# A change to a kernel

A Trainium2 kernel in raw Bass. Each change is traced through the code before it is run; then its result is given, and at the end why.

## The inputs

From the reference program:

~~~python
D_MODEL = 1024
BATCH = 1
SEQ = 2048
DEPTH = 1
MEM_LEN = 256
N_MIXERS = 2
CHUNK = 64
NORM_EPS = 1e-6
GLA_HEADS = 4
GLA_DK = (D_MODEL // 2) // GLA_HEADS
GLA_DV = D_MODEL // GLA_HEADS
GLA_GATE_RANK = 16
GLA_TAU = 16.0
HGRN_EXPAND = 128
HGRN_HEADS = D_MODEL // HGRN_EXPAND
HGRN_DF = HGRN_EXPAND
HGRN_FDIM = HGRN_HEADS * HGRN_DF
HGRN_DI = D_MODEL // HGRN_HEADS
XA_HEADS = 4
XA_DH = 128
XA_DIM = XA_HEADS * XA_DH
MLP_HIDDEN = 4 * D_MODEL
MIX_OUT_DIM = D_MODEL + XA_DIM
GLA_SPLITS = (GLA_HEADS * GLA_DK, GLA_HEADS * GLA_DK, GLA_HEADS * GLA_DV, GLA_GATE_RANK, D_MODEL, XA_DIM)
HGRN_SPLITS = (HGRN_FDIM, HGRN_FDIM, D_MODEL, D_MODEL, XA_DIM)
GLA_IN_DIM = sum(GLA_SPLITS)
HGRN_IN_DIM = sum(HGRN_SPLITS)
kernel_name = "hybrid_gla_hgrn2_memxattn_sqrelu"
_drawn_inputs = setup_inputs
def setup_inputs(seed: int = 0) -> dict:
    key = jax.random.key(seed)
    ks = jax.random.split(key, 20)
    n_gla = len(range(0, DEPTH, N_MIXERS))
    n_hgrn = len(range(1, DEPTH, N_MIXERS))
    f32 = jnp.float32
    def w(k, shape, fan_in):
        return jax.random.normal(k, shape, f32) * (fan_in ** -0.5)
    def gain(k, shape):
        return 1.0 + 0.02 * jax.random.normal(k, shape, f32)
    return {
        "x": jax.random.normal(ks[0], (BATCH, SEQ, D_MODEL), f32),
        "mem": jax.random.normal(ks[1], (BATCH, MEM_LEN, D_MODEL), f32),
        "norm_mix": gain(ks[2], (DEPTH, D_MODEL)),
        "norm_mem": gain(ks[3], (DEPTH, D_MODEL)),
        "w_kv": w(ks[4], (DEPTH, D_MODEL, 2 * XA_DIM), D_MODEL),
        "w_out": w(ks[5], (DEPTH, MIX_OUT_DIM, D_MODEL), MIX_OUT_DIM),
        "norm_mlp": gain(ks[6], (DEPTH, D_MODEL)),
        "w_up": w(ks[7], (DEPTH, D_MODEL, MLP_HIDDEN), D_MODEL),
        "w_down": w(ks[8], (DEPTH, MLP_HIDDEN, D_MODEL), MLP_HIDDEN),
        "gla_w_in": w(ks[9], (n_gla, D_MODEL, GLA_IN_DIM), D_MODEL),
        "gla_w_gate2": w(ks[10], (n_gla, GLA_GATE_RANK, GLA_HEADS * GLA_DK), GLA_GATE_RANK),
        "gla_b_gate": 0.1 * jax.random.normal(ks[11], (n_gla, GLA_HEADS * GLA_DK), f32),
        "gla_out_gain": gain(ks[12], (n_gla, GLA_DV)),
        "hgrn_w_in": w(ks[13], (n_hgrn, D_MODEL, HGRN_IN_DIM), D_MODEL),
        "hgrn_lower_bounds": 0.1 * jax.random.normal(ks[14], (DEPTH, HGRN_FDIM), f32),
        "hgrn_out_gain": gain(ks[15], (n_hgrn, HGRN_DI)),
        "final_norm": gain(ks[16], (D_MODEL,)),
    }
def setup_inputs(seed=0):
    import zlib
    import numpy as np
    out = dict(_drawn_inputs(seed))
    spreads = {}
    factors = {'norm_mix': 2.81,
     'norm_mem': 8.0,
     'norm_mlp': 9.997,
     'gla_out_gain': 18.874,
     'final_norm': 8.103}
    for name, (base, spread) in spreads.items():
        noise = np.random.default_rng([zlib.crc32(name.encode()), seed]).standard_normal(out[name].shape)
        drawn = base * np.exp(spread * noise) if base else spread * noise
        out[name] = __import__('jax').numpy.asarray(drawn.astype(out[name].dtype))
    for name, factor in factors.items():
        out[name] = (out[name] * factor).astype(out[name].dtype)
    return out
~~~

## The kernel

This version passes the check below. Parts that the changes do not touch are left out, as marked.

~~~python
from contextlib import ExitStack
import numpy as np
import concourse.bass as bass
from concourse import mybir
F32 = mybir.dt.float32
F32R = mybir.dt.float32r
BF16 = mybir.dt.bfloat16
U8 = mybir.dt.uint8
ALU = mybir.AluOpType
ACT = mybir.ActivationFunctionType
AX_X = mybir.AxisListType.X
P = 128
D = 1024
KD = D // P
# ... lines 15 to 28 left out
HIDDEN = 4 * D
# ... lines 30 to 50 left out
FCOLS = CHUNK // KD
KG = 4
# ... lines 53 to 58 left out
OPERANDS = 7
A11, A12, A22, S1, S2, S3, S4 = range(OPERANDS)
B11, B21, B22, T1, T3, T4, T2 = range(7)
PRODUCTS = [("M1", A11, B11, (0, 0)), ("M5", S1, T1, (1, 1)), ("M6", S2, T2, (0, 1)), ("M3", S4, B22, (0, 1)),
            ("M7", S3, T3, (1, 1)), ("M2", A12, B21, (0, 0)), ("M4", A22, T4, (1, 0))]
OPERANDS_OF = {name: (a, b, quarter) for name, a, b, quarter in PRODUCTS}
BEGIN = ("M1", "M2", "M5")
SUMS = (S1, S2, S3, S4)
OUT_PIECES = [[("M1", "m", 0)], [("M5", "m", 0)], [("M1", "y", 0), ("M1", "y", 2)], [("M2", "m", 0), ("M2", "y", 0)],
              [("M2", "y", 2), ("M5", "y", 0)], [("M5", "y", 2), ("M6", "m", 0)], [("M6", "y", 0), ("M6", "y", 2)],
              [("M3", "m", 0), ("M3", "y", 0)], [("M3", "y", 2), ("M7", "m", 0)], [("M7", "y", 0), ("M7", "y", 2)],
              [("M4", "m", 0), ("M4", "y", 0)], [("M4", "y", 2)]]
OUT_BANKS = {"M1": 2, "M6": 2, "M7": 2, "M4": 2, "M5": 4, "M3": 4, "M2": 6}
ORDERED = {"M2": "M1", "M3": "M6", "M7": "M5"}
Y_PLACE = {S4: 0, S3: 1, S1: 2, S2: 3}
MEM_PLACE = {S1: 0, S2: 1, S3: 2, S4: 3}
Y_LOWS = [(0, 0), (1, 0), (0, 1), (1, 1), (2, 1), (3, 1)]
UPS = HIDDEN // FCOLS
MLPS = BLOCKS // 2
FIRST_UPS = 3
UP_ORDER = ("M1", "M2", "M6", "M5", "M7", "M3", "M4")
SPLIT_ORDER = ("M1", "M2", "M5", "M6", "M7", "M3", "M4")
UP_STEPS = [(c, name) for c in range(FIRST_UPS) for name in ("M1", "M2")]
UP_STEPS += [(c, name) for name in ("M5", "M6") for c in (2, 1, 0)]
UP_STEPS += [(c, name) for c in (2, 1, 0) for name in ("M7", "M3", "M4")]
UP_SPLITS = UP_STEPS + [(c, name) for c in range(FIRST_UPS, UPS) for name in SPLIT_ORDER]
UP_STEPS += [(c, name) for c in range(FIRST_UPS, UPS) for name in UP_ORDER]
UP_AT = {step: at for at, step in enumerate(UP_SPLITS)}
UP_DONE = [c for c, name in UP_STEPS if name == "M4"]
PART = CHUNK // KG
# ... lines 89 to 98 stand in the diff
DOWN_BANKS = {"M1": 0, "M6": 0, "M7": 0, "M4": 0, "M5": 4, "M3": 4, "M2": 4}
SQUARES_AT = {6 + t: (2, t) for t in range(TILES)}
SQUARES_AT.update({13 + t: (3, t) for t in range(TILES)})
ROWS_STEPS = {16: 2, 19: 3}
NEXT_H_AT = {20: (0, 1), 21: (2, 3), 22: (4, 5), 23: (6, 7)}
# ... lines 104 to 110 stand in the diff
STEPS = 2 * (C_OUT - C_V)
V_ORDER = ("M1", "M2", "M6", "M5", "M7", "M3", "M4")
V_CHUNKS = len(V_ORDER)
V_QUARTERS = (0, 4, 7, 11, 14, 18, 21, 25, 28)
V_BANKS = {"M1": 2, "M6": 2, "M7": 2, "M4": 2, "M2": 4, "M5": 4, "M3": 4}
V_KEPT = {"M2": "M1", "M3": "M6", "M7": "M5"}
V_ROWS = {(0, 0): "M2", (0, 1): "M3", (1, 0): "M4", (1, 1): "M7"}
# ... lines 118 to 120 left out
class Signal:
    def __init__(self, sem, before, per_phase, step=1):
        self.sem, self.before, self.step = sem, before, step
        self.per_phase = per_phase if isinstance(per_phase, list) else [per_phase] * BLOCKS
    def at(self, n, k):
        return self.sem, (self.before + sum(self.per_phase[:n]) + k + 1) * self.step
# ... lines 127 to 182 left out
        for pair in range(2):
# ... lines 184 to 206 left out
def output_uses(n):
# ... lines 208 to 214 left out
    yield from products("M1")
    yield from transposed((0, 0), (1, 0))
    yield from products("M5")
# ... lines 218 to 221 left out
    yield from products("M2")
    if not is_last(n):
        yield from state_uses("su", 3)
    yield from products("M6", "M3", "M7", "M4")
# ... lines 226 to 236 left out
def state_uses(what, c):
# ... lines 238 to 240 left out
    elif what == "su":
        for p in range(2):
            yield (p if last else 3 - p), ("su", c, p)
    elif what == "o":
# ... lines 245 to 248 left out
def up_bank(c, name):
    if name == "M2":
        return 3 if c == FIRST_UPS - 1 else 6 + c % 2
# ... lines 252 to 273 left out
EARLY = UseOrder(early_uses())
USES = []
# ... lines 276 to 312 left out
def build(nc, x, mem, norm_mix, norm_mem, w_kv, w_out, norm_mlp, w_up, w_down, w_in, w_gate2, b_gate,
          out_gain, final_norm, rung_masks, identity, scan_mask, x_columns, mem_columns, w_mix, w_out_mix, w_in_hi, w_in_lo,
          w_v_hi, w_v_lo, u_kept, h_kept, x_kept, out):
    with ExitStack() as ctx:
# ... lines 317 to 569 left out
        s_hi_ready = Signal(sem("s_hi_ready"), 0, len(S_ORDER))
        s_lo_ready = Signal(sem("s_lo_ready"), 0, len(S_LOW_ORDER))
        up_loaded = [Signal(sem(f"up_loaded{s}"), 0, sum(up_slot(c) == s for c in range(UPS)), 16) for s in range(3)]
        up_hi = Signal(sem("up_hi"), 0, len(UP_STEPS))
        up_lo = Signal(sem("up_lo"), 0, len(UP_STEPS))
        up_sum_ready = Signal(sem("up_sum_ready"), 0, len(UP_SUMS))
        relu_ready = Signal(sem("relu_ready"), 0, UPS)
        square_ready = Signal(sem("square_ready"), 0, UPS)
        u_sums_ready = Signal(sem("u_sums_ready"), 0, UPS)
        u_stored = Signal(sem("u_stored"), 0, UPS, 16)
        u_sums_stored = Signal(sem("u_sums_stored"), 0, UPS, 16)
# ... lines 581 to 590 left out
        def bank_count(phase, name, more):
            bank, index = USES[phase].place[name]
            ahead = sum(USES[before].count[bank] for before in range(phase))
# ... lines 594 to 612 left out
        def early_full(name):
            bank, index = EARLY.place[name]
            return bank_full[bank], index + 1
        def early_empty(name):
            bank, index = EARLY.place[name]
            return bank_read[bank], index
        def early_read(name):
            bank, index = EARLY.place[name]
# ... lines 621 to 707 left out
        def _(sp):
# ... lines 709 to 801 left out
            def half_mix_load(j):
                place, c, half = j % MIX_PLACES, j // 2, slice(j % 2 * 256, (j % 2 + 1) * 256)
                if j < 2:
                    sp.wait_ge(*up_hi.at(0, UP_AT[2, "M4"]))
                    sp.wait_ge(*up_lo.at(0, UP_AT[2, "M4"]))
# ... lines 807 to 844 left out
            def load_mixers(n):
                for i in range(1, layout(n).end):
# ... lines 847 to 854 left out
                    elif i < layout(n).out:
# ... lines 856 to 891 left out
            def load_up(m, c):
# ... lines 893 to 896 left out
                elif c == 2:
                    for pair in range(2):
                        sp.wait_ge(*full(2 * m + 1, ("out", "M7", pair)))
                else:
                    sp.wait_ge(*up_hi.at(m, UP_AT[up_ahead(c), "M4"]))
                    sp.wait_ge(*up_lo.at(m, UP_AT[up_ahead(c), "M4"]))
# ... lines 903 to 905 left out
            def store_u(m, c):
                sp.wait_ge(*square_ready.at(m, UP_DONE.index(c)))
                sp.dma_start(u_kept[:, 0:3, c, :], u[:, 0:3, :]).then_inc(u_stored.sem, 16)
            def store_u_sums(m, c):
                sp.wait_ge(*u_sums_ready.at(m, UP_DONE.index(c)))
                sp.dma_start(u_kept[:, 3:OPERANDS, c, :], u[:, 3:OPERANDS, :]).then_inc(u_sums_stored.sem, 16)
            def load_down(m, s):
                name, quarter = DOWN_STEPS[s]
                operand, slot = OPERANDS_OF[name][0], down_slot(s)
                if s < 2:
                    sp.wait_ge(*up_hi.at(m, UP_AT[UPS - 2 + s, "M4"]))
                    sp.wait_ge(*up_lo.at(m, UP_AT[UPS - 2 + s, "M4"]))
# ... lines 918 to 921 left out
                stored = u_stored if operand < S1 else u_sums_stored
                sp.wait_ge(*stored.at(m, UP_DONE.index(DEPTH * quarter + DEPTH - 1)))
                if s == 0 and m:
                    sp.wait_ge(*up_hi.at(m, UP_AT[2, "M4"]))
                    sp.wait_ge(*up_lo.at(m, UP_AT[2, "M4"]))
                elif s == 0:
                    for place in range(MIX_PLACES):
                        sp.wait_ge(half_mix_stored[place], 32 * mix_place_uses(place))
                elif s == 1:
                    sp.wait_ge(*mlp_full(m, ("up", UPS - 1, "M5")))
# ... lines 932 to 936 left out
            def load_rows(m, b):
                sp.wait_ge(*rows_stored.at(2 * m + b, 0))
                if b:
                    for name in ("M6", "M3"):
                        sp.wait_ge(*mlp_full(m, ("up", UPS - 1, name)))
                else:
                    sp.wait_ge(*u_stored.at(m, UPS - 1))
                    sp.wait_ge(*u_sums_stored.at(m, UPS - 1))
                sp.dma_start(ends[b][:], x_kept[:, b, :, :]).then_inc(rows_back[b].sem, 16)
            def load_x_rows(b):
                if b == 2:
                    for name in ("M3", "M4"):
                        sp.wait_ge(*mlp_full(0, ("up", UPS - 1, name)))
# ... lines 950 to 952 left out
            def load_mlp(m):
                load_up(m, 2)
                store_rows(2 * m + 1)
                for at in range(len(UP_STEPS)):
                    if at == UP_AT[1, "M4"] - UP_LEAD:
                        load_up(m, 3)
                    if at == UP_AT[0, "M4"] - UP_LEAD:
                        load_up(m, 4)
                    for c in range(FIRST_UPS, UPS - 2):
                        if at == UP_AT[c, "M4"] - UP_LEAD:
# ... lines 963 to 970 stand in the diff
                        half_mix_store(DOWN_MIX_AT[at - 1])
                    if at == len(UP_STEPS) - 8:
                        load_down(m, 0)
                load_down(m, 1)
                store_u(m, UPS - 1)
                store_u_sums(m, UPS - 1)
                for s in range(2, len(DOWN_STEPS)):
# ... lines 978 to 980 left out
                    if s == 4:
                        sp.wait_ge(*relu_ready.at(m, UPS - 1))
# ... lines 983 to 986 left out
                    if m < MLPS - 1 and s == 14:
                        for name in ("M1", "M7"):
                            sp.wait_ge(*mlp_full(m, ("up", UPS - 1, name)))
# ... lines 990 to 1004 left out
            for p, landed in enumerate((first_half_loaded, raw_loaded[0].sem)):
# ... lines 1006 to 1041 left out
        def _(pool):
# ... lines 1043 to 1072 left out
            def rung_products(n, c, rung):
                if rung > PAIRS:
                    pool.wait_ge(*full(n, ("rung", c, rung - 1, 1)))
                elif c:
# ... lines 1077 to 1079 left out
                for kind, (first, count, _) in enumerate(KINDS):
# ... lines 1081 to 1083 left out
            def diagonal_products(n, c):
                if c:
                    pool.wait_ge(*full(n, ("rung", c - 1, DIAGONAL, 0)))
                elif n == 0:
# ... lines 1088 to 1097 left out
            def mixers(n):
# ... lines 1099 to 1105 left out
                def y_low(c, p):
                    pool.wait_ge(*y_hi_ready.at(n, Y_LOWS.index((c, p))))
# ... lines 1108 to 1152 left out
        def _(act):
# ... lines 1154 to 1259 left out
            def mixers(n):
                enter(mixers_phase(n))
                c_end, c_out, c_r = layout(n).end, layout(n).out, layout(n).r
                def next_chunk(i):
                    if comes_split(n, i + 1):
                        return
                    if i + 1 >= c_out:
                        split_hi_out(n, i + 1)
                    else:
                        split_hi(n, i + 1)
# ... lines 1270 to 1330 left out
                def v_high(e):
                    act.wait_ge(*v_sum_ready.at(n, SUMS.index(e)))
# ... lines 1333 to 1380 left out
                for i in range(C_Q + 1, C_V):
# ... lines 1382 to 1393 left out
                    if v_by_sums(n) and i > C_Q + 1:
                        v_high((S3, S4)[i - C_K])
# ... lines 1396 to 1423 left out
                def mem_sum_high(e):
                    act.wait_ge(*mem_sum_step.at(n, {S1: 2, S2: 2, S3: 0, S4: 3}[e]))
                    nc.scalar.activation(mem_sum_hi[e], mem_sum[:, MEM_PLACE[e], :], ACT.Copy)\
                        .then_inc(mem_sum_hi_ready.sem, 1)
                def y_sum_high(e):
                    act.wait_ge(*y_sum_ready.at(n, sums_order.index(e)))
                    if e == S3:
                        act.wait_ge(*read(n, ("su", TILES - 1, 1) if state_goes_on(n, TILES - 1) else ("o", TILES - 1, 1)))
                    nc.scalar.activation(y_sum_hi[e], y_sum[:, Y_PLACE[e], :], ACT.Copy)\
                        .then_inc(y_sum_hi_ready.sem, 1)
# ... lines 1434 to 1440 left out
                for hs in range(STEPS):
# ... lines 1442 to 1446 left out
                    if v_by_sums(n) and hs >= STEPS - 2:
                        if hs == STEPS - 1:
                            next_chunk(c_out - 1)
                    elif hs % 2 == 0:
                        next_chunk(i)
# ... lines 1452 to 1455 left out
                    before = hs - 1
                    if v_by_sums(n):
                        for name in {1: ("M1",), 3: ("M6",), 5: ("M5",), 8: ("M4",)}.get(hs, ()):
                            copy_v(name)
                    elif 0 <= before < 8 and before // 2 % 2 == 1:
                        d = before // 4
                        for t in v_tiles(before):
# ... lines 1463 to 1471 left out
                    elif hs:
# ... lines 1473 to 1475 left out
                    if hs in (12, 14):
                        mem_sum_high((S1, S2)[hs // 2 - 6])
                    if n == 1 and hs in (2, 8):
                        t_high_part(2 + hs // 8)
                def even_high_part(p):
                    if p == 0:
                        act.wait_ge(*columns_back.at(n // 2, 0))
                        act.wait_ge(*full(n, ("out", "M1", 1)))
# ... lines 1484 to 1489 left out
                def next_h_high(k):
                    act.wait_ge(*columns_scaled.at(n, k))
                    if k == 0:
                        act.wait_ge(*full(n, ("out", "M1", 1)))
                    if k == KG:
                        act.wait_ge(*full(n, ("out", "M4", 1)))
                    nc.scalar.activation(h_hi[:, k, :], columns_early[:, k, :], ACT.Copy, scale=gain_mix[:, k:k + 1])\
                        .then_inc(next_high.sem, 1)
# ... lines 1498 to 1507 left out
                next_chunk(c_out)
                for c, p in Y_LOWS[:2]:
                    y_high(c, p)
                next_chunk(c_out + 1)
# ... lines 1512 to 1517 left out
                next_chunk(c_out + 2)
                mem_sum_high(S4)
                mem_sum_high(S3)
                next_chunk(c_out + 3)
                y_sum_high(S1)
                y_sum_high(S2)
# ... lines 1524 to 1537 stand in the diff
                    for p in range(2, 4):
                        even_high_part(p)
# ... lines 1540 to 1545 stand in the diff
                        up_high(n // 2, s)
# ... lines 1547 to 1554 stand in the diff
                        next_h_high(k)
                for t in range(2, TILES):
                    act.wait_ge(*read(n, ("out", "M4", t - 2)))
                    square(xres[:, t, :], "middle", n, t)
                if n % 2:
                    for s in range(2, UP_LEAD + 1):
                        up_high(n // 2, s)
                    for g in range(KD // 2):
                        last_columns(1, g)
            def up_high(m, s):
                c, name = UP_SPLITS[s]
                operand = OPERANDS_OF[name][1]
                act.wait_ge(*up_loaded[up_slot(c)].at(m, up_load(c)))
                if s < RING:
                    act.wait_ge(*weights_used.at(2 * m + 1, PIECES * (layout(2 * m + 1).end - 2) + s // 2))
                else:
                    act.wait_ge(*mlp_full(m, ("up",) + UP_SPLITS[s - RING]))
                if operand >= T1:
                    act.wait_ge(*up_sum_ready.at(m, UP_SUMS.index((c, operand))))
                nc.scalar.activation(ring_hi[:, s % RING], up_source(c, operand), ACT.Copy).then_inc(up_hi.sem, 1)
            def mlp(m):
                enter(mlp_phase(m))
                def s_high(e):
                    if e == A22:
                        for half in range(2):
                            act.wait_ge(*read(2 * m + 1, ("hT", half, KD // 2 - 1)))
                    else:
                        act.wait_ge(*s_sum_ready.at(m, S_SUM_ORDER.index((e, 1))))
                    nc.scalar.activation(up_operand[e][0], s_sum[e], ACT.Copy).then_inc(s_hi_ready.sem, 1)
                def keep_part(c, name):
                    e = {"M1": 0, "M6": 1, "M5": 2}[name]
                    if c == 2:
                        act.wait_ge(*rows_stored.at(2 * m + 1, 0))
                    elif c > 2:
                        act.wait_ge(*relu_ready.at(m, UP_DONE.index(up_ahead(c))))
# ... lines 1590 to 1612 stand in the diff
                    if s < 2:
                        for before in range(2):
                            act.wait_ge(*mlp_full(m, ("up",) + UP_SPLITS[len(UP_SPLITS) - RING + KG * s + 2 * piece + before]))
                    else:
                        act.wait_ge(*down_used.at(m, PIECES * (s - 2) + piece))
                    nc.scalar.activation(w_hi[:, slot, at], raw[:, slot, at], ACT.Copy).then_inc(down_hi.sem, 1)
                def u_high(s, piece):
                    slot, at = down_slot(s), slice(piece * DEPTH // PIECES, (piece + 1) * DEPTH // PIECES)
                    act.wait_ge(*u_loaded[slot].at(m, s // 2))
                    if s < 2:
                        for name in ("M2",) if s == 0 else ("M6", "M7"):
                            act.wait_ge(*mlp_full(m, ("up", UPS - 1, name)))
# ... lines 1625 to 1627 left out
                def split_down(s):
                    for piece in range(PIECES):
                        down_high(s, piece)
                        u_high(s, piece)
                up_high(m, 6)
                keep_part(0, "M1")
                up_high(m, 7)
                s_high(S1)
                keep_part(1, "M1")
# ... lines 1637 to 1665 stand in the diff
                    nc.scalar.activation(h_hi[:, k, :], columns_late[:, k, :], ACT.Copy, scale=gain_mix[:, k:k + 1])\
                        .then_inc(next_high.sem, 1)
                def half_square(t, half):
                    at, place = slice(half * D // 2, (half + 1) * D // 2), NORMS.index(("final", m, TILES + t))
                    if half:
                        act.wait_ge(*((halves_squared, t) if t else ssq_ready.early(place - 1)))
# ... lines 1672 to 1680 left out
                for s, (name, quarter) in enumerate(DOWN_STEPS):
                    if s + 1 < len(DOWN_STEPS):
                        split_down(s + 1)
                    elif m < MLPS - 1:
                        for piece in range(PIECES):
                            split_hi_piece(2 * m + 2, 0, piece)
                    if m < MLPS - 1:
# ... lines 1688 to 1698 left out
                        for k in NEXT_H_AT.get(s, ()):
                            next_h_high(k)
                    if (name, quarter) == ("M4", 0):
                        for t in range(TILES):
                            act.wait_ge(*mlp_read(m, ("down", "M2", t)))
                            square(ends[0][:, t, :], "final", m, t)
                    if (name, quarter) == ("M4", 2) and m == MLPS - 1:
                        for t in range(TILES):
                            act.wait_ge(*mlp_read(m, ("down", "M7", t)))
# ... lines 1708 to 1720 left out
        def _(dve):
# ... lines 1722 to 1832 left out
            def mixers(n):
                enter(mixers_phase(n))
                c_end, c_out, c_r = layout(n).end, layout(n).out, layout(n).r
                def next_chunk(i):
                    if i + 1 >= c_out:
                        split_lo_out(n, i + 1)
                    elif not comes_split(n, i + 1):
                        split_lo(n, i + 1)
                    if n == 0 and not C_Q < i < C_V:
                        mix_sums(i + 1)
# ... lines 1843 to 1976 left out
                def v_low(e):
                    dve.wait_ge(*v_high_ready.at(n, SUMS.index(e)))
                    dve.wait_ge(*v_sum_ready.at(n, {S1: 1, S2: 3, S3: 2, S4: 3}[e]))
# ... lines 1980 to 2063 left out
                def mem_sums(step):
                    s1, s2, s3, s4 = (mem_sum[:, MEM_PLACE[e], :] for e in (S1, S2, S3, S4))
# ... lines 2066 to 2070 left out
                def y_sums(*which):
                    a11, a21 = (rows[:].rearrange("p c x -> p (c x)") for rows in (scratch, y_rows))
                    a12, a22 = (late_rows[:, 2 * t:2 * t + 2, :].rearrange("p c x -> p (c x)") for t in range(2))
                    s1, s2, s3, s4 = (y_sum[:, Y_PLACE[e], :] for e in (S1, S2, S3, S4))
                    for e in which:
                        to, a, b, op = {S1: (s1, a21, a22, ALU.add), S2: (s2, s1, a11, ALU.subtract),
                                        S3: (s3, a11, a21, ALU.subtract), S4: (s4, a12, s2, ALU.subtract)}[e]
                        if e == S1:
                            for p in range(2):
                                dve.wait_ge(*read(n, ("oT", TILES - 1, p)))
                        elif e != S3:
                            dve.wait_ge(*y_sum_ready.at(n, {S2: 0, S4: 1}[e]))
                        nc.vector.tensor_tensor(to, a, b, op).then_inc(y_sum_ready.sem, 1)
                def mem_sum_low(e):
                    dve.wait_ge(*mem_sum_hi_ready.at(n, sums_order.index(e)))
# ... lines 2086 to 2089 left out
                def y_sum_low(e):
                    dve.wait_ge(*y_sum_hi_ready.at(n, sums_order.index(e)))
                    dve.wait_ge(*y_sum_ready.at(n, {S1: 1, S2: 2, S4: 2, S3: 3}[e]))
# ... lines 2093 to 2103 left out
                for hs in range(STEPS):
# ... lines 2105 to 2113 left out
                    if v_by_sums(n) and hs >= STEPS - 2:
                        if hs == STEPS - 1:
                            next_chunk(c_out - 1)
                    elif hs % 2 == 0:
                        next_chunk(i)
# ... lines 2119 to 2126 left out
                    if v_by_sums(n) and hs == 0:
                        v_low(S4)
                    if v_by_sums(n):
                        for name in {2: ("M2",), 5: ("M7",), 7: ("M3",)}.get(hs, ()):
# ... lines 2131 to 2135 left out
                    elif hs:
# ... lines 2137 to 2145 left out
                    if hs in (13, 15):
                        mem_sum_low((S1, S2)[hs // 2 - 6])
                silu(KD - 1)
                next_chunk(c_out)
# ... lines 2150 to 2152 left out
                next_chunk(c_out + 1)
# ... lines 2154 to 2156 left out
                next_chunk(c_out + 2)
                for p in range(2):
                    gate_output(TILES - 1, p)
                y_sums(S1, S2)
                next_chunk(c_out + 3)
# ... lines 2162 to 2164 left out
                next_chunk(c_out + 4)
                def add_product(name, pairs=(0, 1)):
                    row, col = OPERANDS_OF[name][2]
                    for pair in pairs:
                        if name in ORDERED:
                            dve.wait_ge(*read(n, ("out", ORDERED[name], pair)))
                        t, cols = 2 * row + pair, slice(512 * col, 512 * (col + 1))
                        dve.wait_ge(*full(n, ("out", name, pair)))
                        nc.vector.tensor_tensor(xres[:, t, cols], bank(("out", name, pair)), xres[:, t, cols], ALU.add)\
                            .then_inc(bank_read[bank_of(("out", name, pair))], 1)
                def norm_ms(t):
                    mean_square("middle", n, t)
                def norm_scale(t):
                    scale_tile(xres[:, t, :], hn[:, t, :], "middle", n, t)
                def next_h_low(k):
                    next_low(n + 1, k)
                def even_low_part(p):
                    dve.wait_ge(*even_high.at(n // 2, p))
                    high, low = up_operand[A11 if p < 2 else A12]
                    at = slice(2 * (p % 2), 2 * (p % 2) + 2)
                    nc.vector.tensor_tensor(low[:, at, :], columns_early[:, 2 * p:2 * p + 2, :], high[:, at, :].bitcast(F32),
                                            ALU.subtract).then_inc(even_low.sem, 1)
                def scale_column(b, k):
                    if k == 0:
                        dve.wait_ge(*(read(0, ("rows", 1)) if b == 1 else mlp_read(0, ("rows", 3))))
                    if k % 2 == 0:
                        dve.wait_ge(*columns_loaded[k // 2].at(b - 1, 0))
                    nc.vector.tensor_tensor(columns(b)[:, k, :], columns(b)[:, k, :], rows_next[:], ALU.mult)\
# ... lines 2193 to 2203 stand in the diff
                y_sum_low(S3)
                next_chunk(c_out + 7)
                add_product("M2")
                add_product("M6")
# ... lines 2208 to 2232 stand in the diff
                    up_low(m, 2)
                    for t in range(2, TILES):
                        norm_scale(t)
                    up_sum(m, 1, T1, T3)
                    up_low(m, 3)
                    up_low(m, 4)
# ... lines 2239 to 2255 stand in the diff
                        norm_scale(t)
                restart()
            def next_low(b, k):
                dve.wait_ge(*next_high.at(b - 1, k))
                nc.vector.scalar_tensor_tensor(
                    out=h_lo[:, k, :], in0=columns(b)[:, k, :], scalar=gain_mix[:, k:k + 1],
                    in1=h_hi[:, k, :].bitcast(F32), op0=ALU.mult, op1=ALU.subtract).then_inc(h_low_ready.sem, 1)
            def up_sum(m, c, *which):
                b11, b12, b21, b22 = (up_parts(c)[:, KG * k:KG * (k + 1), f, :] for k in range(2) for f in range(2))
                for e in which:
                    to, a, b = {T1: (b11, b12, b11), T3: (b12, b22, b12), T2: (b11, b22, b11), T4: (b21, b21, b11)}[e]
                    index = UP_SUMS.index((c, e))
                    if e in (T2, T4):
                        dve.wait_ge(*up_sum_ready.at(m, UP_SUMS.index((c, T1 if e == T2 else T2))))
                    nc.vector.tensor_tensor(to, a, b, ALU.subtract).then_inc(up_sum_ready.sem, 1)
            def up_low(m, s):
                c, name = UP_SPLITS[s]
                dve.wait_ge(*up_hi.at(m, s))
                nc.vector.tensor_tensor(ring_lo[:, s % RING], up_source(c, OPERANDS_OF[name][1]),
                                        ring_hi[:, s % RING].bitcast(F32), ALU.subtract).then_inc(up_lo.sem, 1)
            def up_low_and_sums(m, s):
                c, name = UP_SPLITS[s]
                up_low(m, s)
                if name == "M1":
                    up_sum(m, c, T1, T3)
                elif name == "M5":
                    up_sum(m, c, T2, T4)
            def h_sum(m, e, half=None):
                at = slice(0, BLOCK) if half is None else slice(half * HALF, (half + 1) * HALF)
                a11, a12, a21, a22, s1 = (w[:, :, at] for w in (columns_early[:, 0:KG, :], columns_early[:, KG:KD, :], a21_sum,
                                                               a22_sum, s1_sum))
                to, a, b, op = {S1: (s1, a21, a22, ALU.add), S3: (a21, a11, a21, ALU.subtract),
                                S2: (a11, a22, a21, ALU.subtract), S4: (a12, a12, a11, ALU.subtract)}[e]
                if e == S1:
                    for g in range(KD // 2):
                        dve.wait_ge(*read(2 * m + 1, ("hT", half, g)))
                elif e == S3:
                    dve.wait_ge(*even_low.at(m, 3))
                    dve.wait_ge(*s_sum_ready.at(m, S_SUM_ORDER.index((S1, half))))
                elif e == S2:
                    dve.wait_ge(*s_sum_ready.at(m, S_SUM_ORDER.index((S3, 1))))
                else:
                    dve.wait_ge(*s_sum_ready.at(m, S_SUM_ORDER.index((S2, 1))))
                nc.vector.tensor_tensor(to, a, b, op).then_inc(s_sum_ready.sem, 1)
            def mlp(m):
                enter(mlp_phase(m))
                def s_low(e):
                    dve.wait_ge(*s_hi_ready.at(m, S_ORDER.index(e)))
                    behind = {S2: S4, A22: S2}.get(e, e)
                    dve.wait_ge(*s_sum_ready.at(m, S_SUM_ORDER.index((behind, 1))))
                    high, lower = up_operand[e]
                    nc.vector.tensor_tensor(lower, s_sum[e], high.bitcast(F32), ALU.subtract).then_inc(s_lo_ready.sem, 1)
                def add_part(c, name):
                    e, kept = {"M2": (0, "M1"), "M7": (2, "M5"), "M3": (1, "M6")}[name]
                    dve.wait_ge(*mlp_full(m, ("up", c, name)))
                    dve.wait_ge(*mlp_read(m, ("up", c, kept)))
                    nc.vector.tensor_tensor(up_home(c, e), bank(("up", c, name)), up_home(c, e), ALU.add)\
                        .then_inc(bank_read[bank_of(("up", c, name))], 1)
                def u_sums(c):
                    at = UP_DONE.index(c)
                    dve.wait_ge(*square_ready.at(m, at))
                    if at:
                        dve.wait_ge(*u_sums_stored.at(m, at - 1))
                    a11, a12, a22, s1, s2, s3, s4, a21 = (u[:, e, :] for e in range(OPERANDS + 1))
                    link(nc.vector.tensor_tensor(s1, a21, a22, ALU.add))
                    nc.vector.tensor_tensor(s3, a11, a21, ALU.subtract)
                    link(nc.vector.tensor_tensor(s2, s1, a11, ALU.subtract))
                    nc.vector.tensor_tensor(s4, a12, s2, ALU.subtract).then_inc(u_sums_ready.sem, 1)
# ... lines 2324 to 2337 left out
                def split_down(s):
                    for piece in range(PIECES):
                        down_low(s, piece)
                        u_low(s, piece)
                def add_down(name, t):
                    b, col = OPERANDS_OF[name][2]
                    cols = slice(512 * col, 512 * (col + 1))
                    if name == "M1" or name == "M5":
# ... lines 2346 to 2354 left out
                    nc.vector.scalar_tensor_tensor(out=to, in0=to, scalar=rstd[:, col:col + 1], in1=gain_fin[:],
                                                   op0=ALU.mult, op1=ALU.mult).then_inc(out_ready.sem, 1)
                h_sum(m, S1, 1)
                up_low(m, 5)
                h_sum(m, S3, 1)
# ... lines 2360 to 2399 stand in the diff
                    if quarter == 0 and s:
                        for t in range(TILES):
                            add_down(DOWN_STEPS[s - 1][0], t)
                    if s + 1 < len(DOWN_STEPS):
                        split_down(s + 1)
                    elif m < MLPS - 1:
# ... lines 2406 to 2459 left out
        def _(pe):
# ... lines 2461 to 2568 left out
            def mixers(n):
                enter(mixers_phase(n))
                c_end, c_out, c_r = layout(n).end, layout(n).out, layout(n).r
# ... lines 2572 to 2727 left out
                def out_part(i, piece, pairs=(0, 1)):
# ... lines 2729 to 2733 left out
                    if operand in sums_order:
                        ready = y_sum_lo_ready if part == "y" else mem_sum_lo_ready
                        pe.wait_ge(*ready.at(n, sums_order.index(operand)))
                    for pair in pairs:
                        if part == "m":
                            pe.wait_ge(*empty(n, ("out", name, pair)))
                        elif operand not in sums_order:
                            c, p = {A11: 0, A12: 0, A22: 2}[operand] + pair, int(operand != A11)
                            pe.wait_ge(*mix_ready.at(n, Y_LOWS.index((c, p))))
# ... lines 2743 to 2791 left out
                def v_quarter(quarter):
# ... lines 2793 to 2800 left out
                    if piece == 0:
                        pe.wait_ge(*empty(n, ("v", name, pair)))
                        if operand in SUMS:
                            pe.wait_ge(*v_low_ready.at(n, SUMS.index(operand)))
# ... lines 2805 to 2888 left out
            def mlp(m):
                enter(mlp_phase(m))
                def up_product(s):
# ... lines 2892 to 2896 left out
                    if operand in S_ORDER and c == 2:
                        pe.wait_ge(*s_hi_ready.at(m, S_ORDER.index(operand)))
                        pe.wait_ge(*s_lo_ready.at(m, S_LOW_ORDER.index(operand)))
# ... lines 2900 to 3001 left out
~~~

## The check

Each version is built for the chip and then run in the instruction-level simulator with its race detector on. The run must end, and the outputs must be finite and agree with the reference within bounds. A version can fail by a data race, a semaphore race, a deadlock, NaN or inf, wrong values, a read of memory that it has not written, or a refusal by the build. The simulator fills memory that was never written with NaN and refuses most reads of bytes that still belong to an earlier tile.

## Change 1, to the kernel above

~~~diff
--- before.py
+++ after.py
@@ -89,10 +89,10 @@
 RING = 2 * CHUNK // PART
 UP_LEAD = 5
 UP_SUMS = [(c, e) for c, name in UP_SPLITS if name in ("M1", "M5") for e in ((T1, T3) if name == "M1" else (T2, T4))]
-UP_ENDS = {15: 2, 20: 1, 25: 0, 30: 3, 36: 4, **{UP_AT[c, "M4"] + 1: c for c in range(5, UPS)}}
+UP_ENDS = {15: 2, 20: 1, 25: 0, 30: 3, **{UP_AT[c, "M4"] + 1: c for c in range(4, UPS)}}
 FIRST_STEPS = 9
 S_SUM_ORDER = ((S1, 0), (S3, 0), (S1, 1), (S3, 1), (S2, 1), (S4, 1))
-S_ORDER, S_LOW_ORDER = (S1, S3, S2, S4, A22), (S1, S2, S3, S4, A22)
+S_ORDER, S_LOW_ORDER = (S1, S3, A22, S2, S4), (S1, S2, S3, S4, A22)
 QUARTERS = 4
 DEPTH = UPS // QUARTERS
 DOWN_STEPS = [(name, quarter) for name, _, _, _ in PRODUCTS for quarter in range(QUARTERS)]
@@ -104,7 +104,8 @@
 OUT_MIX = 6
 OUT_MIX_SLOT = (0, 1, 2, 0, 1, 1)
 DOWN_MIX = 2 * UPS
-DOWN_MIX_AT = {18 + 5 * j // 2: j for j in range(DOWN_MIX)}
+MIX_STEPS = (0, 3, 4)
+DOWN_MIX_AT = {UP_AT[FIRST_UPS + j // 3, "M1"] + MIX_STEPS[j % 3]: j for j in range(DOWN_MIX)}
 MIX_PLACES = 3
 def mix_place_uses(place):
     return len(range(place, DOWN_MIX, MIX_PLACES))
@@ -963,8 +964,8 @@
                             load_up(m, c + 2)
                     if at - 1 in UP_ENDS:
                         store_u(m, UP_ENDS[at - 1])
-                    if at - 3 in UP_ENDS:
-                        store_u_sums(m, UP_ENDS[at - 3])
+                    if at - 2 in UP_ENDS:
+                        store_u_sums(m, UP_ENDS[at - 2])
                     if m == 0 and at + 3 in DOWN_MIX_AT:
                         half_mix_load(DOWN_MIX_AT[at + 3])
                     if m == 0 and at - 1 in DOWN_MIX_AT:
@@ -1524,14 +1525,17 @@
                 next_chunk(c_out + 4)
                 next_chunk(c_out + 5)
                 y_sum_high(S4)
-                y_sum_high(S3)
                 for c, p in Y_LOWS[4:]:
                     y_high(c, p)
+                y_sum_high(S3)
                 next_chunk(c_out + 6)
                 next_chunk(c_out + 7)
                 if n % 2:
                     for p in range(2):
                         even_high_part(p)
+                else:
+                    for k in range(2):
+                        next_h_high(k)
                 next_chunk(c_out + 8)
                 next_chunk(c_out + 9)
                 if n % 2:
@@ -1540,6 +1544,9 @@
                 for t in range(2):
                     act.wait_ge(*read(n, ("out", "M3", t)))
                     square(xres[:, t, :], "middle", n, t)
+                if n % 2 == 0:
+                    for k in range(2, KG):
+                        next_h_high(k)
                 next_chunk(c_end - 2)
                 if n % 2:
                     for s in range(2):
@@ -1547,8 +1554,6 @@
                     for g in range(KD // 2):
                         last_columns(0, g)
                 else:
-                    for k in range(KG):
-                        next_h_high(k)
                     for piece in range(PIECES):
                         split_hi_piece(n + 1, 0, piece)
                     for k in range(KG, KD):
@@ -1590,23 +1595,31 @@
                     act.wait_ge(*mlp_full(m, ("up", c, name)))
                     nc.scalar.activation(up_home(c, e), bank(("up", c, name)), ACT.Copy)\
                         .then_inc(bank_read[bank_of(("up", c, name))], 1)
-                def make_u(c):
+                def last_relu(c):
                     before = UP_DONE.index(c) - 1
                     if before >= 0:
-                        act.wait_ge(*u_stored.at(m, before))
                         act.wait_ge(*u_sums_ready.at(m, before))
                     act.wait_ge(*mlp_full(m, ("up", c, "M4")))
                     nc.scalar.activation(u[:, A21, :], bank(("up", c, "M4")), ACT.Relu)\
                         .then_inc(bank_read[bank_of(("up", c, "M4"))], 1)
+                def part_relus(c):
+                    before = UP_DONE.index(c) - 1
+                    if before >= 0:
+                        act.wait_ge(*u_stored.at(m, before))
                     for name in ("M2", "M7", "M3"):
                         act.wait_ge(*mlp_read(m, ("up", c, name)))
                     for e in range(3):
                         last = nc.scalar.activation(u[:, e, :], up_home(c, e), ACT.Relu)
                     last.then_inc(relu_ready.sem, 1)
+                def squares(c):
                     act.wait_ge(*mlp_read(m, ("up", c, "M4")))
                     nc.scalar.activation(u[:, A21, :], u[:, A21, :], ACT.Square)
-                    act.wait_ge(*relu_ready.at(m, before + 1))
+                    act.wait_ge(*relu_ready.at(m, UP_DONE.index(c)))
                     nc.scalar.activation(u[:, 0:3, :], u[:, 0:3, :], ACT.Square).then_inc(square_ready.sem, 1)
+                def make_u(c):
+                    last_relu(c)
+                    part_relus(c)
+                    squares(c)
                 def down_high(s, piece):
                     slot, at = down_slot(s), slice(piece * CHUNK // PIECES, (piece + 1) * CHUNK // PIECES)
                     act.wait_ge(*down_loaded[slot].at(m, s // 2))
@@ -1637,29 +1650,51 @@
                 up_high(m, 8)
                 s_high(S3)
                 keep_part(2, "M1")
+                s_high(A22)
                 s_high(S2)
                 up_high(m, 9)
                 keep_part(2, "M5")
                 keep_part(1, "M5")
                 up_high(m, 10)
-                s_high(S4)
                 up_high(m, 11)
                 keep_part(0, "M5")
                 up_high(m, 12)
-                s_high(A22)
+                s_high(S4)
                 up_high(m, 13)
                 up_high(m, 14)
-                for at, (c, name) in enumerate(UP_STEPS):
+                for at, (c, name) in enumerate(UP_STEPS[:UP_AT[FIRST_UPS, "M1"]]):
                     if at < FIRST_STEPS:
                         continue
-                    if at + UP_LEAD + 1 < len(UP_STEPS):
-                        up_high(m, at + UP_LEAD + 1)
+                    up_high(m, at + UP_LEAD + 1)
                     if name in ("M1", "M5", "M6"):
                         keep_part(c, name)
                     if at in UP_ENDS:
                         make_u(UP_ENDS[at])
-                    if at == len(UP_STEPS) - 3:
-                        split_down(0)
+                def more_high(s):
+                    if s < len(UP_STEPS):
+                        up_high(m, s)
+                for c in range(FIRST_UPS, UPS):
+                    s = UP_AT[c, "M1"]
+                    up_high(m, s + 6)
+                    if s in UP_ENDS:
+                        last_relu(UP_ENDS[s])
+                    more_high(s + 7)
+                    if s in UP_ENDS:
+                        part_relus(UP_ENDS[s])
+                    keep_part(c, "M1")
+                    if s in UP_ENDS:
+                        squares(UP_ENDS[s])
+                    more_high(s + 8)
+                    more_high(s + 9)
+                    keep_part(c, "M6")
+                    if s + 2 in UP_ENDS:
+                        make_u(UP_ENDS[s + 2])
+                    keep_part(c, "M5")
+                    if s + 4 in UP_ENDS:
+                        make_u(UP_ENDS[s + 4])
+                    for ahead in range(s + 10, s + 13):
+                        more_high(ahead)
+                split_down(0)
                 make_u(UPS - 1)
                 def next_h_high(k):
                     act.wait_ge(*columns_scaled.at(1, k))
@@ -2193,11 +2228,15 @@
                         .then_inc(columns_scaled.sem, 1)
                 dve.wait_ge(*xres_loaded.at(n, 0))
                 add_product("M1")
-                y_sums(S4, S3)
+                y_sums(S4)
                 y_sum_low(S2)
                 next_chunk(c_out + 5)
+                y_sums(S3)
                 add_product("M5")
                 mem_sum_low(S4)
+                if n % 2 == 0:
+                    for k in range(2):
+                        scale_column(n + 1, k)
                 next_chunk(c_out + 6)
                 y_sum_low(S4)
                 mem_sum_low(S3)
@@ -2208,25 +2247,27 @@
                 next_chunk(c_out + 8)
                 add_product("M3")
                 next_chunk(c_out + 9)
-                add_product("M7")
+                add_product("M7", (0,))
+                if n % 2 == 0:
+                    for k in range(2, KG):
+                        scale_column(n + 1, k)
+                add_product("M7", (1,))
                 for t in range(2):
                     norm_ms(t)
                 if n % 2:
-                    for p in range(4):
+                    m = n // 2
+                    even_low_part(0)
+                    for t in range(2):
+                        norm_scale(t)
+                    even_low_part(1)
+                    next_chunk(c_end - 2)
+                    for p in range(2, 4):
                         even_low_part(p)
-                else:
-                    for k in range(KG):
-                        scale_column(n + 1, k)
-                next_chunk(c_end - 2)
-                for t in range(2):
-                    norm_scale(t)
-                if n % 2:
-                    m = n // 2
                     up_low(m, 0)
+                    add_product("M4", (0,))
+                    up_low(m, 1)
+                    add_product("M4", (1,))
                     up_sum(m, 0, T1, T3)
-                    up_low(m, 1)
-                    for pair in range(2):
-                        add_product("M4", (pair,))
                     norm_ms(2)
                     h_sum(m, S1, 0)
                     norm_ms(3)
@@ -2239,17 +2280,20 @@
                     up_sum(m, 2, T1, T3)
                     h_sum(m, S3, 0)
                 else:
+                    next_chunk(c_end - 2)
+                    for k in range(2):
+                        next_h_low(k)
                     split_lo_piece(n + 1, 0, 0)
-                    for k in range(KG):
+                    for k in range(2, KG):
                         next_h_low(k)
+                    for t in range(2):
+                        norm_scale(t)
+                    for k in range(KG, KD):
+                        scale_column(n + 1, k)
                     split_lo_piece(n + 1, 0, 1)
                     for k in range(KG, KD):
-                        scale_column(n + 1, k)
-                    add_product("M4", (0,))
-                    next_h_low(KG)
-                    add_product("M4", (1,))
-                    for k in range(KG + 1, KD):
                         next_h_low(k)
+                    add_product("M4")
                     for t in range(2, TILES):
                         norm_ms(t)
                     for t in range(2, TILES):
@@ -2360,40 +2404,65 @@
                 s_low(S1)
                 up_low(m, 6)
                 up_low(m, 7)
+                h_sum(m, S2)
+                up_low(m, 8)
                 add_part(2, "M2")
-                h_sum(m, S2)
                 up_sum(m, 2, T2, T4)
-                up_low(m, 8)
                 h_sum(m, S4)
+                s_low(S2)
                 up_low(m, 9)
-                s_low(S2)
                 up_sum(m, 1, T2, T4)
                 up_low(m, 10)
                 up_sum(m, 0, T2, T4)
+                up_low(m, 11)
                 s_low(S3)
-                up_low(m, 11)
                 up_low(m, 12)
                 s_low(S4)
-                add_part(0, "M2")
                 up_low(m, 13)
                 s_low(A22)
-                add_part(1, "M2")
-                for at, (c, name) in enumerate(UP_STEPS):
+                for c in range(2):
+                    add_part(c, "M2")
+                for at, (c, name) in enumerate(UP_STEPS[:UP_AT[FIRST_UPS, "M1"]]):
                     if at < FIRST_STEPS:
                         continue
-                    if at + UP_LEAD < len(UP_STEPS):
-                        up_low_and_sums(m, at + UP_LEAD)
+                    up_low_and_sums(m, at + UP_LEAD)
                     if name == "M7":
                         add_part(c, "M7")
                     elif name == "M4":
                         add_part(c, "M3")
-                    elif name == "M5" and c >= FIRST_UPS:
-                        add_part(c, "M2")
                     if at - 2 in UP_ENDS:
                         u_sums(UP_ENDS[at - 2])
+                def more_low(s):
+                    if s < len(UP_STEPS):
+                        up_low_and_sums(m, s)
+                def more_mixes(at):
                     if m == 0 and at in DOWN_MIX_AT:
                         half_mix_sums(DOWN_MIX_AT[at])
-                split_down(0)
+                for c in range(FIRST_UPS, UPS):
+                    s = UP_AT[c, "M1"]
+                    up_low_and_sums(m, s + 5)
+                    up_low_and_sums(m, s + 6)
+                    if s - 1 in UP_ENDS:
+                        u_sums(UP_ENDS[s - 1])
+                    more_low(s + 7)
+                    more_mixes(s)
+                    if s in UP_ENDS:
+                        u_sums(UP_ENDS[s])
+                    more_low(s + 8)
+                    add_part(c, "M2")
+                    more_mixes(s + 3)
+                    more_low(s + 9)
+                    add_part(c, "M7")
+                    more_mixes(s + 4)
+                    if c == UPS - 1:
+                        split_down(0)
+                    more_low(s + 10)
+                    if s + 2 in UP_ENDS:
+                        u_sums(UP_ENDS[s + 2])
+                    add_part(c, "M3")
+                    if s + 4 in UP_ENDS:
+                        u_sums(UP_ENDS[s + 4])
+                    more_low(s + 11)
                 u_sums(UPS - 1)
                 restart()
                 for s, (name, quarter) in enumerate(DOWN_STEPS):
~~~

### Trace

1. The diff, hunk by hunk.
- `UP_ENDS`: chunk 4 moves from key 36 to 35. `S_ORDER` puts A22 third. `DOWN_MIX_AT` becomes base+0, +3, +4 of chunk 3 + j//3.
- SP: `store_u_sums` goes from three steps behind an end to two.
- ACT mixers: `y_sum_high(S3)` moves behind two `y_high`; even-block `next_h_high` is split and moved earlier.
- ACT mlp: `make_u` is split in three; `s_high(A22)` moves earlier and S4 later; the loop from chunk 3 is rewritten.
- DVE mixers: `y_sums`, `scale_column`, `norm_scale`, `even_low_part`, `next_h_low` and M4's addition are reordered.
- DVE mlp: the prologue is reordered, the loop is rewritten per chunk, and `split_down(0)` moves before `add_part(15, "M3")`.

2. Constants. CHUNK is left out. A product has one f half of FCOLS on its partitions; 128 there gives FCOLS = 256, UPS = 16, RING = 8. Bases are 21, 28, ..., 105 for c = 3..15; M4 of c is at base+6 in both lists. Could `UP_AT[FIRST_UPS + j // 3, "M1"]` miss a key? j runs to 31, so c reaches 13 and the last key is 91+3 = 94. No key is missing and none repeats.

3. Coverage of `up_high`. Mixers issue 0–5, the prologue 6–14, the first loop (at 9..20) 15–26. Chunk 3: 27, 28, 29, 30, then `range(s + 10, s + 13)` = 31–33. Chunk 4 starts at 34. Chunk 14 (s = 98) ends with 108–110, and chunk 15 issues 111; `more_high` drops the rest. In order, each once.

4. Coverage of `up_low`. Mixers and `up_low(m, 5)` give 0–5, the prologue 6–13, the first loop 14–25, chunk 3 26–32, chunk 4 from 33, chunk 15 110 and 111. Complete. The sums follow M1 and M5 as before, so T2 overwrites b11 only after M5's low part of T1.

5. Are any ends lost? `UP_ENDS` is 15:2, 20:1, 25:0, 30:3, 35:4, 42:5, ..., 105:14, 112:15. ACT: 15 and 20 in the first loop; 25 = 21+4; 30 = 28+2; from 35 each key is s of the next chunk. DVE: 17 in the loop takes chunk 2; s-1 = 20 takes chunk 1; 25, 30 and 35 onward match; 15 is explicit. Each is met once, in `UP_DONE` order.

6. The split of `make_u`. `last_relu` writes u[A21] (index 7) after `u_sums_ready` of the chunk before. Does it need `u_stored`? The stores cover 0:3 and 3:7, so index 7 is never stored. `part_relus` writes 0:3 after `u_stored`; the earlier wait on `u_sums_ready` also covers DVE's reads of 0:3. `squares` waits for M4's read and for relu_ready at its own index. No missing order here.

7. Steady chunk c, looking for a cycle. ACT `up_high(s+9)` needs T1 of c+1, which DVE makes after `more_low(s+7)`, needing only `up_high(s+7)`. DVE's `u_sums(c-1)` needs `squares(c-1)`, behind `keep_part(c,"M1")`; that needs PE M1, whose low part s is already made. ACT `up_high(s+10)` needs T2, made after `more_low(s+9)`, before `add_part(c,"M7")`. `up_high(s+12)` needs PE M7, whose low part s+4 came from the preceding chunk. `part_relus(c-1)` needs `add_part(c-1,"M3")`, in DVE's preceding chunk. No cycle in the printed waits; part of the bank map is left out.

8. Transition chunks. In chunk 3, ACT's `make_u(0)` waits for `u_sums_ready` of chunk 1; DVE does that at s-1 = 20, before `more_low(28)`. In chunk 4, `make_u(3)` stands before `keep_part(4,"M5")`; it needs `u_sums(0)`, finished in DVE's chunk 3, and the store of u(0), at SP step 26. DVE's `add_part(4,"M7")` waits on that keep only. It goes through.

9. SP. A mix with key A is loaded at A-3 and stored at A+1; place j%3 recurs seven steps later, so the old store at A-6 precedes the load at A-3. `store_u_sums(1)` at 22 stands before the load of key 25, but `u_sums(1)` precedes every mix on DVE. `store_u_sums(3)` at 32 waits for DVE behind keys 31 and 32, loaded at 28 and 29. `store_u_sums(0)` at 27 waits behind keys 24 and 25, loaded at 21 and 22. From chunk 5, sums follow key s, loaded at s-3. `load_up(5)` at 22 precedes ACT's need for step 35.

10. Prologue. ACT increments `s_hi_ready` for S1, S3, A22, S2, S4, which is the new `S_ORDER`; DVE's lows go S1, S2, S3, S4, A22, the unchanged `S_LOW_ORDER`. Is A22's high written too early? Its former place followed `up_high(12)`, hence full of (2, M1); the new one follows `keep_part(2,"M1")`, which waits on the same full. Its source a22 is never a target of `h_sum`. `s_low(S2)` still follows `h_sum(S4)`, which reads S2. `up_high(9)` needs T2 of 2, produced before `s_low(S2)`. The additions of M2 for chunks 0 and 1 already stood behind `keep_part(0,"M5")`; `up_high(13)` adds only full(2, M2).

11. `split_down(0)` on DVE waits on ACT's, after `keep_part(15,"M5")`, which needs nothing from `add_part(15,"M3")`. `load_down(m, 0)` is issued at SP step 104, and its wait on up_lo 104 is met in chunk 14 (s+6). The destination of `split_down(0)`'s u parts was freed by M2 through `u_high`'s wait. `down_low` and `u_low` themselves are left out.

12. Mixers. `y_sum_ready` keeps S1, S2, S4, S3; `y_sums(S3)` precedes DVE's `next_chunk(c_out + 6)`, which ACT reaches after `y_sum_high(S3)`. Early `next_h_high(0)` still has `act.wait_ge(*full(n, ("out", "M1", 1)))`, and k = KG still waits for M4. `scale_column` keeps its load wait; the issue point of that load is left out. Counters stay in k order.

13. Does `norm_scale` before `next_chunk(c_end - 2)` lose an ordering in odd blocks? With one chunk per piece, that split would imply PE finished chunk c_end-3, M7's last piece; `add_product("M7", (1,))` already waited for it. In even blocks M4's addition waits behind `next_h_low(KG..)`, whose highs precede ACT's squares, so no cycle forms. up_low(0) still precedes T1 over b11.

14. Weighing. No printed line yields a fault. The riskiest new access is the early write of h_hi[:, 0:2] in even blocks, closed by the wait on full of M1; the unseen remainder is the column load's place on SP, where a deadlock could lie. The forecast is a pass.

Verdict before the run: it passes the check (chance of passing: 83 in 100).

### Result

The version passed the check.

## Why change 1 passed

A near version deadlocked:

~~~text
DeadlockException: Deadlock detected!
simulate(): machine quiescent with 22 timeline(s) still parked — deadlock:
  core 0 I-14782: parked on SemWait { wait: SyncWait { sync_type: semaphore, id: 226, ant_name: Some("s_lo_ready"), wait_mode: sem_ge_imm, wait_value: Some(2), wait_reg: None }, receive_overhead_ns: 12 }
  core 0 I-1773: parked on SemWait { wait: SyncWait { sync_type: semaphore, id: 162, ant_name: Some("ms_ready"), wait_mode: sem_ge_imm, wait_value: Some(19), wait_reg: None }, receive_overhead_ns: 35 }
[cut]
~~~

From that version to this one:

~~~diff
--- before.py
+++ after.py
@@ -2406,13 +2406,13 @@
                 up_low(m, 7)
                 h_sum(m, S2)
+                up_low(m, 8)
                 add_part(2, "M2")
                 up_sum(m, 2, T2, T4)
-                up_low(m, 8)
+                h_sum(m, S4)
+                s_low(S2)
                 up_low(m, 9)
-                s_low(S2)
                 up_sum(m, 1, T2, T4)
                 up_low(m, 10)
                 up_sum(m, 0, T2, T4)
-                h_sum(m, S4)
                 up_low(m, 11)
                 s_low(S3)
~~~

The riskiest place is the DVE prologue of `mlp`, where sums and their low parts share one in-order queue. `s_low(S2)` maps S2 through `behind = {S2: S4, A22: S2}.get(e, e)` and then waits on `s_sum_ready` at the index of `(S4, 1)`. Only `h_sum(m, S4)`, on that same queue, makes that increment. This version issues `h_sum(m, S4)` directly before `s_low(S2)`, so the wait can be met.

The near version issued `s_low(S2)` after `up_low(m, 9)` and left `h_sum(m, S4)` below `up_sum(m, 0, T2, T4)`. DVE then waits for its own later instruction. S2 stands second in `S_LOW_ORDER`, so its low part is the second increment of `s_lo_ready` in the first phase. The message shows a wait on `s_lo_ready` for value 2; that is likely PE's `up_product` for (2, "M6"), whose operand is S2. The parked `ms_ready` wait for 19 is not tied to a printed line, and the other parked instructions are cut.

The rule comes from the code: a wait on an in-order queue must not stand ahead of its only increment on that queue. Moving `up_low(m, 8)` is not needed to explain the deadlock.

On a chip. No chip run of this version is shown, and a pass in the simulator leaves that open.

The trace in hindsight. The forecast was right. Step 10 decided it, with "`s_low(S2)` still follows `h_sum(S4)`". It gave only the read of S2 as the reason, not the wait on `s_sum_ready` through `behind`, which is what the near version hung on.

Step 8 is false in "waits on that keep only": `add_part(4, "M7")` also waits on `mlp_full(m, ("up", c, name))`, PE's M7 product. The verdict does not change.

The counts 15–26, 26–32, key 94 and `up_lo` 104 recount correctly. Step 2's CHUNK, step 7's bank map, step 11's low parts, step 12's column load and step 13's one chunk per piece rest on left-out lines or a guess. The pass settles the deadlock doubts of steps 7 and 12 for the simulator only.

To carry over. When sums and their low parts are reordered on one in-order queue, resolve each wait on a sum made there through its index map, here `behind`, and check that the increment it needs is issued earlier on that queue.
